# Indexer logits of the sparse attention: from one float32 matmul to three float32r matmuls on split operands

A Trainium2 kernel in raw Bass, reviewed for correctness before it was run.

## The reference

~~~python
import jax, jax.numpy as jnp
from jax import lax
import numpy as np
D_MODEL = 2048
BATCH = 1
SEQ = 256
DEPTH = 1
RMS_EPS = 1e-6
ATTN_HEADS = 16
ATTN_HEAD_DIM = 128
Q_LORA = 512
KV_LORA = 256
IDX_HEADS = 16
IDX_DIM = 64
INDEX_TOPK = 256
Q_BLOCK = 128
SSM_EXPAND = 2
SSM_INNER = SSM_EXPAND * D_MODEL
SSM_HEAD_DIM = 64
SSM_HEADS = SSM_INNER // SSM_HEAD_DIM
SSM_GROUPS = 8
SSM_HEADS_PER_GROUP = SSM_HEADS // SSM_GROUPS
SSM_STATE = 128
SSM_CONV = 4
SSM_CONV_DIM = SSM_INNER + 2 * SSM_GROUPS * SSM_STATE
SSM_CHUNK = 256
PEER_HEADS = 8
PEER_NKEYS = 128
PEER_EXPERTS = PEER_NKEYS * PEER_NKEYS
PEER_KEY_DIM = 128
PEER_TOPK = 16
PEER_BLOCK = 128
IN_WIDTHS = (Q_LORA, KV_LORA, IDX_DIM, IDX_HEADS, SSM_INNER, SSM_CONV_DIM, SSM_HEADS, D_MODEL, D_MODEL)
IN_WIDTH = sum(IN_WIDTHS)
IN_OFFSETS = tuple(int(o) for o in np.cumsum(IN_WIDTHS)[:-1])
kernel_name = "hybrid_dsa_mamba2_peer_block"
def rms_norm(x, g):
    xf = x.astype(jnp.float32)
    y = xf * lax.rsqrt(jnp.mean(xf * xf, axis=-1, keepdims=True) + RMS_EPS)
    return (y * g.astype(jnp.float32)).astype(x.dtype)
def to_blocks(a, blk):
    b, s = a.shape[:2]
    return a.reshape(b, s // blk, blk, *a.shape[2:]).swapaxes(0, 1)
def from_blocks(a):
    nb, b, blk = a.shape[:3]
    return a.swapaxes(0, 1).reshape(b, nb * blk, *a.shape[3:])
def sparse_attention(q, k, v, q_idx, k_idx, w_idx):
    b, s = q.shape[:2]
    k_top = min(INDEX_TOPK, s // 4)
    n_blk = s // Q_BLOCK
    s_pos = jnp.arange(s)
    scale = ATTN_HEAD_DIM ** -0.5
    idx_scale = IDX_DIM ** -0.5
    def block(args):
        t0, qb, qib, wib = args
        t_pos = t0 + jnp.arange(Q_BLOCK)
        logits = jnp.einsum('bqhd,bsd->bqhs', qib, k_idx)
        score = jnp.einsum('bqhs,bqh->bqs', jax.nn.relu(logits), wib).astype(jnp.float32) * idx_scale
        causal = s_pos[None, :] <= t_pos[:, None]
        score = jnp.where(causal[None], score, -jnp.inf)
        _, sel = lax.top_k(score, k_top)
        kg = jax.vmap(lambda kk, ii: kk[ii])(k, sel)
        vg = jax.vmap(lambda vv, ii: vv[ii])(v, sel)
        att = jnp.einsum('bqhd,bqkhd->bqhk', qb, kg).astype(jnp.float32) * scale
        valid = sel <= t_pos[None, :, None]
        att = jnp.where(valid[:, :, None, :], att, -jnp.inf)
        p = jax.nn.softmax(att, axis=-1).astype(vg.dtype)
        return jnp.einsum('bqhk,bqkhd->bqhd', p, vg)
    t0s = jnp.arange(n_blk) * Q_BLOCK
    out = lax.map(block, (t0s, to_blocks(q, Q_BLOCK), to_blocks(q_idx, Q_BLOCK), to_blocks(w_idx, Q_BLOCK)))
    return from_blocks(out)
def ssd_scan(xs, dt, a_neg, bm, cm):
    b, s = xs.shape[:2]
    pad = (-s) % SSM_CHUNK
    n_c = (s + pad) // SSM_CHUNK
    def chunks(a):
        a = jnp.pad(a, [(0, 0), (0, pad)] + [(0, 0)] * (a.ndim - 2))
        return a.reshape(b, n_c, SSM_CHUNK, *a.shape[2:]).swapaxes(0, 1)
    causal = jnp.tril(jnp.ones((SSM_CHUNK, SSM_CHUNK), bool))
    def step(state, inp):
        xc, dtc, bc, cc = inp
        cum = jnp.cumsum(dtc * a_neg, axis=1)
        diff = cum[:, :, None, :] - cum[:, None, :, :]
        decay = jnp.exp(jnp.where(causal[None, :, :, None], diff, -jnp.inf))
        cb = jnp.repeat(jnp.einsum('btgn,bsgn->btsg', cc, bc), SSM_HEADS_PER_GROUP, axis=-1)
        y_intra = jnp.einsum('btsh,bshp->bthp', cb * decay * dtc[:, None, :, :], xc)
        ch = jnp.repeat(cc, SSM_HEADS_PER_GROUP, axis=2)
        bh = jnp.repeat(bc, SSM_HEADS_PER_GROUP, axis=2)
        y_inter = jnp.einsum('bthn,bhpn->bthp', ch, state) * jnp.exp(cum)[..., None]
        w_end = jnp.exp(cum[:, -1:, :] - cum) * dtc
        new_state = state * jnp.exp(cum[:, -1, :])[:, :, None, None] + jnp.einsum('bsh,bshn,bshp->bhpn', w_end, bh, xc)
        return new_state, y_intra + y_inter
    state0 = jnp.zeros((b, SSM_HEADS, SSM_HEAD_DIM, SSM_STATE), jnp.float32)
    _, y = lax.scan(step, state0, (chunks(xs), chunks(dt), chunks(bm), chunks(cm)))
    return y.swapaxes(0, 1).reshape(b, n_c * SSM_CHUNK, SSM_HEADS, SSM_HEAD_DIM)[:, :s]
def mamba2_mixer(z, xbc, dt_raw, conv_w, conv_b, dt_bias, a_log, d_skip, g_ssm):
    b, s = z.shape[:2]
    xbc = lax.conv_general_dilated(xbc, conv_w[:, None, :], window_strides=(1,), padding=[(SSM_CONV - 1, 0)],
                                   dimension_numbers=('NWC', 'WIO', 'NWC'), feature_group_count=SSM_CONV_DIM) + conv_b
    xbc = jax.nn.silu(xbc)
    xs, bm, cm = jnp.split(xbc, [SSM_INNER, SSM_INNER + SSM_GROUPS * SSM_STATE], axis=-1)
    xs = xs.reshape(b, s, SSM_HEADS, SSM_HEAD_DIM).astype(jnp.float32)
    bm = bm.reshape(b, s, SSM_GROUPS, SSM_STATE).astype(jnp.float32)
    cm = cm.reshape(b, s, SSM_GROUPS, SSM_STATE).astype(jnp.float32)
    dt = jax.nn.softplus(dt_raw.astype(jnp.float32) + dt_bias.astype(jnp.float32))
    a_neg = -jnp.exp(a_log.astype(jnp.float32))
    y = ssd_scan(xs, dt, a_neg, bm, cm)
    y = y + d_skip.astype(jnp.float32)[:, None] * xs
    y = y.reshape(b, s, SSM_INNER) * jax.nn.silu(z.astype(jnp.float32))
    yg = y.reshape(b, s, SSM_GROUPS, SSM_INNER // SSM_GROUPS)
    yg = yg * lax.rsqrt(jnp.mean(yg * yg, axis=-1, keepdims=True) + RMS_EPS)
    y = yg.reshape(b, s, SSM_INNER) * g_ssm.astype(jnp.float32)
    return y.astype(z.dtype)
def peer_ffn(h, w_peer_q, peer_keys, peer_u, peer_v):
    b, s, _ = h.shape
    q = (h @ w_peer_q).reshape(b, s, PEER_HEADS, 2, PEER_KEY_DIM)
    sc = jnp.einsum('bshcd,hckd->bshck', q, peer_keys).astype(jnp.float32)
    s1, i1 = lax.top_k(sc[..., 0, :], PEER_TOPK)
    s2, i2 = lax.top_k(sc[..., 1, :], PEER_TOPK)
    cand_s = (s1[..., :, None] + s2[..., None, :]).reshape(b, s, PEER_HEADS, PEER_TOPK * PEER_TOPK)
    cand_i = (i1[..., :, None] * PEER_NKEYS + i2[..., None, :]).reshape(b, s, PEER_HEADS, PEER_TOPK * PEER_TOPK)
    top_s, pos = lax.top_k(cand_s, PEER_TOPK)
    eid = jnp.take_along_axis(cand_i, pos, axis=-1)
    gate = jax.nn.softmax(top_s, axis=-1).astype(h.dtype)
    def block(args):
        hb, eb, gb = args
        u = peer_u[eb]
        act = jax.nn.gelu(jnp.einsum('bthkd,btd->bthk', u, hb), approximate=False)
        vv = peer_v[eb]
        return jnp.einsum('bthk,bthkd->btd', gb * act, vv)
    out = lax.map(block, (to_blocks(h, PEER_BLOCK), to_blocks(eid, PEER_BLOCK), to_blocks(gate, PEER_BLOCK)))
    return from_blocks(out)
def hybrid_layer(x, g_norm1, w_in, g_cq, g_ckv, w_uq, w_ukv, g_qn, g_kn, w_iq, w_o_attn,
                 conv_w, conv_b, dt_bias, a_log, d_skip, g_ssm, w_o_ssm, w_out,
                 g_norm2, w_peer_q, peer_keys, peer_u, peer_v):
    b, s, _ = x.shape
    h = rms_norm(x, g_norm1)
    proj = h @ w_in
    c_q, c_kv, k_idx, w_idx, z, xbc, dt_raw, gate_a, gate_b = jnp.split(proj, IN_OFFSETS, axis=-1)
    cq = rms_norm(c_q, g_cq)
    ckv = rms_norm(c_kv, g_ckv)
    q = rms_norm((cq @ w_uq).reshape(b, s, ATTN_HEADS, ATTN_HEAD_DIM), g_qn)
    kv = (ckv @ w_ukv).reshape(b, s, ATTN_HEADS, 2 * ATTN_HEAD_DIM)
    k = rms_norm(kv[..., :ATTN_HEAD_DIM], g_kn)
    v = kv[..., ATTN_HEAD_DIM:]
    q_idx = (cq @ w_iq).reshape(b, s, IDX_HEADS, IDX_DIM)
    attn = sparse_attention(q, k, v, q_idx, k_idx, w_idx * IDX_HEADS ** -0.5)
    y_a = attn.reshape(b, s, ATTN_HEADS * ATTN_HEAD_DIM) @ w_o_attn
    y_b = mamba2_mixer(z, xbc, dt_raw, conv_w, conv_b, dt_bias, a_log, d_skip, g_ssm) @ w_o_ssm
    mixed = jax.nn.sigmoid(gate_a) * y_a + jax.nn.sigmoid(gate_b) * y_b
    x = x + mixed @ w_out
    x = x + peer_ffn(rms_norm(x, g_norm2), w_peer_q, peer_keys, peer_u, peer_v)
    return x
def setup_inputs(seed: int = 0) -> dict:
    key = jax.random.key(seed)
    ks = jax.random.split(key, 26)
    L = DEPTH
    f32 = jnp.float32
    def nrm(k, shape, fan_in):
        return jax.random.normal(k, shape, f32) * (fan_in ** -0.5)
    def gain(k, n):
        return 1.0 + 0.02 * jax.random.normal(k, (L, n), f32)
    dt0 = jnp.exp(jax.random.uniform(ks[13], (L, SSM_HEADS), f32, minval=float(np.log(1e-3)), maxval=float(np.log(1e-1))))
    return {
        "x": jax.random.normal(ks[0], (BATCH, SEQ, D_MODEL), f32),
        "g_norm1": gain(ks[1], D_MODEL),
        "w_in": nrm(ks[2], (L, D_MODEL, IN_WIDTH), D_MODEL),
        "g_cq": gain(ks[3], Q_LORA),
        "g_ckv": gain(ks[4], KV_LORA),
        "w_uq": nrm(ks[5], (L, Q_LORA, ATTN_HEADS * ATTN_HEAD_DIM), Q_LORA),
        "w_ukv": nrm(ks[6], (L, KV_LORA, ATTN_HEADS * 2 * ATTN_HEAD_DIM), KV_LORA),
        "g_qn": gain(ks[7], ATTN_HEAD_DIM),
        "g_kn": gain(ks[8], ATTN_HEAD_DIM),
        "w_iq": nrm(ks[9], (L, Q_LORA, IDX_HEADS * IDX_DIM), Q_LORA),
        "w_o_attn": nrm(ks[10], (L, ATTN_HEADS * ATTN_HEAD_DIM, D_MODEL), ATTN_HEADS * ATTN_HEAD_DIM),
        "conv_w": nrm(ks[11], (L, SSM_CONV, SSM_CONV_DIM), SSM_CONV),
        "conv_b": 0.02 * jax.random.normal(ks[12], (L, SSM_CONV_DIM), f32),
        "dt_bias": dt0 + jnp.log(-jnp.expm1(-dt0)),
        "a_log": jnp.log(jax.random.uniform(ks[14], (L, SSM_HEADS), f32, minval=1.0, maxval=16.0)),
        "d_skip": 1.0 + 0.1 * jax.random.normal(ks[15], (L, SSM_HEADS), f32),
        "g_ssm": gain(ks[16], SSM_INNER),
        "w_o_ssm": nrm(ks[17], (L, SSM_INNER, D_MODEL), SSM_INNER),
        "w_out": nrm(ks[18], (L, D_MODEL, D_MODEL), D_MODEL),
        "g_norm2": gain(ks[19], D_MODEL),
        "w_peer_q": nrm(ks[20], (L, D_MODEL, PEER_HEADS * 2 * PEER_KEY_DIM), D_MODEL),
        "peer_keys": nrm(ks[21], (L, PEER_HEADS, 2, PEER_NKEYS, PEER_KEY_DIM), PEER_KEY_DIM),
        "peer_u": nrm(ks[22], (L, PEER_EXPERTS, D_MODEL), D_MODEL),
        "peer_v": nrm(ks[23], (L, PEER_EXPERTS, D_MODEL), PEER_HEADS),
    }
def reference(x, g_norm1, w_in, g_cq, g_ckv, w_uq, w_ukv, g_qn, g_kn, w_iq, w_o_attn,
              conv_w, conv_b, dt_bias, a_log, d_skip, g_ssm, w_o_ssm, w_out,
              g_norm2, w_peer_q, peer_keys, peer_u, peer_v):
    for layer in range(DEPTH):
        x = hybrid_layer(x, g_norm1[layer], w_in[layer], g_cq[layer], g_ckv[layer], w_uq[layer], w_ukv[layer],
                         g_qn[layer], g_kn[layer], w_iq[layer], w_o_attn[layer],
                         conv_w[layer], conv_b[layer], dt_bias[layer], a_log[layer], d_skip[layer], g_ssm[layer],
                         w_o_ssm[layer], w_out[layer], g_norm2[layer], w_peer_q[layer], peer_keys[layer],
                         peer_u[layer], peer_v[layer])
    return x
_drawn_inputs = setup_inputs
def setup_inputs(seed=0):
    import zlib
    import numpy as np
    out = dict(_drawn_inputs(seed))
    spreads = {}
    factors = {'g_cq': 3.142,
     'g_ckv': 5.605,
     'g_qn': 6.281,
     'g_kn': 7.519,
     'g_ssm': 16.726,
     'conv_b': 3.958,
     'g_norm2': 7.468}
    for name, (base, spread) in spreads.items():
        noise = np.random.default_rng([zlib.crc32(name.encode()), seed]).standard_normal(out[name].shape)
        drawn = base * np.exp(spread * noise) if base else spread * noise
        out[name] = __import__('jax').numpy.asarray(drawn.astype(out[name].dtype))
    for name, factor in factors.items():
        out[name] = (out[name] * factor).astype(out[name].dtype)
    return out
~~~

## The kernel before

This version passed the check below.

Parts that the change does not touch are left out, as marked.

~~~python
from contextlib import ExitStack
import concourse.bass as bass
from concourse import mybir
ALU = mybir.AluOpType
ACT = mybir.ActivationFunctionType
AX = mybir.AxisListType
F32 = mybir.dt.float32
F32R = mybir.dt.float32r
I32 = mybir.dt.int32
U32 = mybir.dt.uint32
P = 128
BANK = 512
PIECE_KC = 2
RING = 4
AHEAD = RING - 1
GATHERS = 8
EARLY = 4
NEG = -1.0e30
FAR = 3.0e38
TAKEN = -3.4e38
EPS = 1e-6
RSQRT_MAGIC = float(0x5F3759DF)
# ... lines 23 to 41 left out
def hybrid_block(nc, x, g_norm1, w_in, g_cq, g_ckv, w_uq, w_ukv, g_qn, g_kn, w_iq, w_o_attn,
                 conv_w, conv_b, dt_bias, a_log, d_skip, g_ssm, w_o_ssm, w_out,
                 g_norm2, w_peer_q, peer_keys, peer_u, peer_v, out):
    T, D = x.shape[1], x.shape[2]
    NT = T // P
    KC = D // P
    QL, KVL = g_cq.shape[1], g_ckv.shape[1]
    HD = g_qn.shape[1]
    HEADS = w_uq.shape[2] // HD
    IDXH = 16
    IDXD = w_iq.shape[2] // IDXH
    TOPK = T // 4
    SH = dt_bias.shape[1]
    INNER = g_ssm.shape[1]
    SG = 8
    GH = SH // SG
    SHD = INNER // SH
    CONVD = conv_w.shape[2]
    CC = CONVD // P
    XC = INNER // P
    TAPS = conv_w.shape[1]
    PH = peer_keys.shape[1]
    NK = peer_keys.shape[3]
    PK = 16
# ... lines 66 to 75 left out
    KP = KC // PIECE_KC
# ... lines 77 to 79 left out
    J = 4
    J_P = 2 + 2 + KP
    n_ya = n_attn + J * J_P
    n_ssm = n_ya + 4 * KP
    G_P = 4 * KP
# ... lines 85 to 110 left out
    COLS = 5 * CC + KC + XC + (QL + KVL) // P + 2 + KC
# ... lines 112 to 114 left out
    rq_i = sb("rq_i", [P, 16], I32)
    rq_a = sb("rq_a", [P, 16])
    ss = sb("ss", [P, 16])
    rstd = sb("rstd", [P, 16])
    per_head = sb("per_head", [P, 5, SH])
    da_split = sb("da_split", [P, 4, SH], F32R)
    r_act = top[0]
    act_hi = sb("act_hi", [P, KC, T], F32R)
    act_lo = sb("act_lo", [P, KC, T], F32R)
    w_raw = sb("w_raw", [P, RING, PIECE_KC, BANK])
    w_hi = sb("w_hi", [P, RING, PIECE_KC, BANK], F32R)
    w_lo = sb("w_lo", [P, RING, PIECE_KC, BANK], F32R)
    conv_g = sb("conv_g", [P, TAPS + 1, 4])
    r_bc = top[0]
    bc_t = sb("bc_t", [P, 2 * SG, T])
    r_after_bc = top[0]
    attn_hi = sb("attn_hi", [P, HEADS, T], F32R)
    attn_lo = sb("attn_lo", [P, HEADS, T], F32R)
    r_after_attn = top[0]
    cqt_hi = sb("cqt_hi", [P, QL // P, T], F32R)
    cqt_lo = sb("cqt_lo", [P, QL // P, T], F32R)
    ckvt_hi = sb("ckvt_hi", [P, KVL // P, T], F32R)
    ckvt_lo = sb("ckvt_lo", [P, KVL // P, T], F32R)
    r_qi = top[0]
    qi_t = sb("qi_t", [P, IDXH * IDXD // P, T])
    r_after_qi = top[0]
    ki_t = sb("ki_t", [P, T])
    score = sb("score", [P, NT, T])
    relu = sb("relu", [P, 2, NT, T])
    causal = sb("causal", [P, NT, T])
    keep_c = sb("keep_c", [P, 3 * P])
    keep = sb("keep", [P, 3 * P])
    m8 = sb("m8", [P, 8])
    sq = sb("sq", [P, 8, HD])
    prob = sb("prob", [P, 4, 3 * P])
    row_max = sb("row_max", [P, 4, NT])
    row_sum = sb("row_sum", [P, 4, NT])
    row_inv = sb("row_inv", [P, 4, NT])
    widx = sb("widx", [P, NT, IDXH])
    r_attn_end = top[0]
    top[0] = r_qi
    q_raw = sb("q_raw", [P, NT, 4, HD])
    prob_t = sb("prob_t", [P, 2, 3 * P])
    assert top[0] <= r_after_qi
    top[0] = r_attn_end
    kv_raw = sb("kv_raw", [P, NT, 4, 2 * HD])
    q_t = sb("q_t", [P, 4, T])
    k_t = sb("k_t", [P, 4, T])
    top[0] = r_after_bc
    x_sb = sb("x_sb", [P, NT, D])
    x_junk = sb("x_junk", [P, D])
    rows = sb("rows", [P, 3, P])
    cqn = sb("cqn", [P, NT, QL])
    assert top[0] <= r_after_attn
    top[0] = r_attn_end
    ckvn = sb("ckvn", [P, NT, KVL])
    kidx2 = sb("kidx2", [P, NT, 2, IDXD])
    sp = sb("sp", [P, 8, NT * SH])
    x_junk2 = sb("x_junk2", [P, D])
    top[0] = r_after_bc
    gate_b = sb("gate_b", [P, NT, D])
    yb = sb("yb", [P, NT, D])
    ya = sb("ya", [P, NT, D])
    r_after_y = top[0]
    gate_a = sb("gate_a", [P, NT, BANK // 2])
    bc_g = sb("bc_g", [P, 2, T])
    per_head_g = sb("per_head_g", [P, 5, GH])
    da_g = sb("da_g", [P, 4, GH], F32R)
    gain_g = sb("gain_g", [P, 4])
    mix_t = sb("mix_t", [P, GH, 3 * P])
    x_ch = sb("x_ch", [P, 4, T])
    x_tok = sb("x_tok", [P, NT, BANK])
    top[0] -= 2 * 4 * 4 * T
    y_skip = sb("y_skip", [P, NT, BANK])
    top[0] += 4 * NT * BANK
    z_act = sb("z_act", [P, NT, BANK])
    yt_hi = sb("yt_hi", [P, 4, T], F32R)
    yt_lo = sb("yt_lo", [P, 4, T], F32R)
    top[0] = r_after_y
    x1 = sb("x1", [P, NT, D])
    r_keys = top[0]
    keys = sb("keys", [P, 2 * PH, P])
    top[0] = r_keys
    h2 = sb("h2", [P, NT, D])
# ... lines 199 to 236 left out
    with ExitStack() as ctx:
        def sem(name):
            return ctx.enter_context(nc.semaphore(name))
        acc = [ctx.enter_context(nc.psum_tensor(f"acc{i}", [P, 2, BANK], F32)) for i in "AB"]
        A, B = acc
        small = ctx.enter_context(nc.psum_tensor("small", [P, 2, BANK], F32))
        pair_d = ctx.enter_context(nc.psum_tensor("pair_d", [P, 2, BANK], F32))
        raw_landed = [sem(f"raw_landed{i}") for i in range(RING)]
        hi_split = sem("hi_split")
        lo_split = sem("lo_split")
        w_used = sem("w_used")
        acc_free_act = sem("acc_free_act")
        acc_free_dve = sem("acc_free_dve")
        small_full = sem("small_full")
        small_free_act = sem("small_free_act")
        small_free_dve = sem("small_free_dve")
        turned_hi = sem("turned_hi")
        rows_landed = sem("rows_landed")
        x_landed = [sem(f"x_landed{t}") for t in range(NT)]
        steps_landed = sem("steps_landed")
        consts = sem("consts")
        pool_step = sem("pool_step")
        dve_step = sem("dve_step")
        dve_passed = sem("dve_passed")
        pool_passed = sem("pool_passed")
        x_squared = sem("x_squared")
        x_rstd = sem("x_rstd")
        xn_ready = sem("xn_ready")
        squared = sem("squared")
        sp_in = sem("sp_in")
        sp_exp = sem("sp_exp")
        da_ready = sem("da_ready")
        da_hi = sem("da_hi")
        da_lo = sem("da_lo")
        relu_used = sem("relu_used")
        conv_g_ready = sem("conv_g_ready")
        conv_biased = sem("conv_biased")
        conv_done = sem("conv_done")
        conv_act = sem("conv_act")
        sq_used = sem("sq_used")
        qn_ready = sem("qn_ready")
        masked = sem("masked")
        exped = sem("exped")
        probs = sem("probs")
        heads_full = sem("heads_full")
        group_ready = sem("group_ready")
        cb_full = sem("cb_full")
        mixed_t = sem("mixed_t")
        skip_ready = sem("skip_ready")
        y_full = sem("y_full")
        y_taken = sem("y_taken")
        y_gated = sem("y_gated")
        y_squared = sem("y_squared")
        yn_ready = sem("yn_ready")
        yb_ready = sem("yb_ready")
        gated_a = sem("gated_a")
# ... lines 293 to 313 left out
        J_AD = 3
        J_U, J_ACT, J_DVE = 12, 4, 8
        sf_act_j, sf_dve_j = IDXH, U_first + 4 + 1
        U_ssm = U_attn + J * J_U
        G_U, G_ACT, G_DVE = 12, 10, 2
# ... lines 319 to 328 left out
        N_CONSTS = 7
        CQ_AT = (4, 5)
        FIRST_TOP = KP
        TOP_TICKS = 3
        X1_AT = (4, 5)
        SCORES_AT = 0
        UNIT_ROWS = 2 * PK
# ... lines 336 to 427 left out
        def _(pool):
# ... lines 429 to 457 left out
            taps = columns[:, 0:(TAPS + 1) * CC].rearrange("p (k c) -> p k c", c=CC)
            pool.wait_ge(small_free_dve, 1)
            with pool.Fori(0, J) as j:
                pool.wait_ge(acc_free_dve, j * J_AD + af_dve_j)
                pool.tensor_copy(conv_g[:, :, :], taps[:, :, bass.ds(j * 4 + XC, 4)]).then_inc(conv_g_ready, 1)
            pool.wait_ge(steps_landed, 48)
            pool.wait_ge(da_lo, 1)
            pool.wait_ge(small_free_dve, sf_dve_j)
            steps.mark(pool.tensor_copy(per_head[:, 4, :], steps_bc[:, 2, :]))
            steps.wait()
            pool.wait_ge(conv_act, 4)
            pool.wait_ge(acc_free_act, af_act_g)
            pool.memset(yb[:, :, :], 0.0).then_inc(yb_ready, 1)
            bc_pairs = bc_t[:, :, :].rearrange("p (k g) t -> p k g t", k=2)
            with pool.Fori(0, SG) as g:
                pool.wait_ge(small_free_dve, g * G_DVE + sf_dve_g)
                pool.tensor_copy(conv_g[:, :, :], taps[:, :, bass.ds(g * 4, 4)]).then_inc(group_ready, 1)
                pool.tensor_copy(bc_g[:, :, :], bc_pairs[:, :, bass.ds(g, 1), :].rearrange("p k g t -> p k (g t)")).then_inc(group_ready, 1)
# ... lines 476 to 480 left out
                for t in range(NT):
                    pool.tensor_tensor(y_skip[:, t, :].rearrange("p (h c) -> p h c", c=SHD),
                                       x_tok[:, t, :].rearrange("p (h c) -> p h c", c=SHD),
                                       per_head_g[:, 4, :].unsqueeze(2).broadcast_to([P, GH, SHD]),
                                       ALU.mult).then_inc(skip_ready, 1)
                pool.wait_ge(acc_free_act, g * 2 + (af_act_g + 2))
                ya_cols = ya[:, :, bass.ds(g * (BANK // 2), BANK // 2)]
                pool.tensor_tensor(ya_cols, ya_cols, gate_a[:, :, :], ALU.mult).then_inc(gated_a, 1)
            pool.wait_ge(gated_a, SG)
            for d in range(4):
# ... lines 491 to 494 left out
                pool.tensor_tensor(ya[:, :, cols], ya[:, :, cols], yb[:, :, cols], ALU.add).then_inc(mixed, 1)
            pool.wait_ge(small_free_dve, sf_dve_l)
            pool.wait_ge(acc_free_dve, af_dve_l)
            for t in range(NT):
                pool.dma_start(x1[:, t, :], x[0, t * P:(t + 1) * P, :]).then_inc(late_landed[0], 16)
            pool.dma_start(keys[:, :, :], peer_keys[0].rearrange("h c k d -> k (h c) d")).then_inc(late_landed[1], 16)
            pool.dma_start(gain2[:, :], g_norm2[0:1, :].broadcast_to([P, D])).then_inc(late_landed[2], 16)
            pool.wait_ge(small_free_dve, sf_dve_l + 8)
            for t in range(NT):
                pool.memset(sc[t][:, 2 * PH:2 * PH + 2, :], 0.0).then_inc(sc_padded, 1)
# ... lines 505 to 527 left out
        def _(act):
# ... lines 529 to 574 left out
            c_cqg = 5 * CC + KC + XC
            act.wait_ge(small_free_dve, 1)
            for r in range(2):
                turn_hi(U_turn_x + r, (U_turn_x + r) % 2, act_hi, g1, 2 * r)
            for n in range(AHEAD):
                split(At(n))
            for n in range(2 * KP + 4):
                tick(At(n))
                if n + 2 < KP:
                    turn_hi(U_turn_x + n + 2, (U_turn_x + n) % 2, act_hi, g1, 2 * (n + 2))
                if n == KP - 1:
                    done(act, At(n))
                    for t in range(NT):
                        act.activation(sq_flat[:, t * BANK:t * BANK + QL], A[:, t, 0:QL], ACT.Square,
                                       accum_out=ss[:, t:t + 1]).then_inc(squared, 1)
                if n - KP in CQ_AT:
                    r = CQ_AT.index(n - KP)
                    turn_hi(U_first + r, (U_first + r) % 2, cqt_hi, columns[:, c_cqg:c_cqg + 4], 2 * r)
                if n == 2 * KP - 1:
                    done(act, At(n))
                    act.wait_ge(acc_free_dve, 1)
                    for t in range(NT):
                        act.activation(sq_flat[:, t * BANK:t * BANK + KVL], B[:, t, 0:KVL], ACT.Square,
                                       accum_out=ss[:, t:t + 1]).then_inc(squared, 1)
                if n == n_idx:
                    act.wait_ge(sp_in, 1)
                    act.activation(sp[:, 2, :], sp[:, 1, :], ACT.Exp).then_inc(sp_exp, 1)
                    act.wait_ge(steps_landed, 48)
                    act.activation(sp[:, 7, 0:SH], steps_bc[:, 1, :], ACT.Exp).then_inc(sp_exp, 1)
                if n in (n_idx + 1, n_idx + 3):
                    b = (n - n_idx) // 2
                    done(act, At(n))
                    act.activation(qi_t[:, 4 * b:4 * b + 4, :].rearrange("p c t -> p (c t)"),
                                   (A, pair_d)[b][:, :, :].rearrange("p b n -> p (b n)"),
                                   ACT.Copy).then_inc(acc_free_act, 1)
            turn_hi(U_first + 2, U_first % 2, ckvt_hi, columns[:, c_cqg + 4:c_cqg + 6], 0)
            for h in range(IDXH):
                full(U_idx + h)
                if h >= 2:
                    act.wait_ge(relu_used, h - 1)
                act.activation(relu[:, h % 2].rearrange("p t s -> p (t s)"), small[:, (U_idx + h) % 2, :],
                               ACT.Relu).then_inc(small_free_act, 1)
                if h == 13:
                    act.wait_ge(da_ready, 1)
                    act.activation(da_split[:, 0:2, :], sp[:, 6, :].rearrange("p (t h) -> p t h", t=NT),
                                   ACT.Copy).then_inc(da_hi, 1)
            for k in range(2):
                tick(At(n_attn + k))
            q_gain, k_gain = columns[:, c_cqg + 6:c_cqg + 7], columns[:, c_cqg + 7:c_cqg + 8]
            with act.Fori(0, J) as j:
                def at(k):
                    return At(n_attn + k, j, J_P)
                def use(k):
                    return j * J_U + (U_attn + k)
                done(act, at(1))
                act.wait_ge(acc_free_dve, j * J_AD + (af_dve_j - 1))
                act.activation(sq_flat[:, :], B[:, :, :].rearrange("p t n -> p (t n)"), ACT.Square).then_inc(squared, 1)
                act.activation(q_raw[:, :, :, :].rearrange("p t h d -> p (t h d)"),
                               B[:, :, :].rearrange("p t n -> p (t n)"), ACT.Copy).then_inc(acc_free_act, 1)
                for k in range(2):
                    tick(at(2 + k))
# ... lines 636 to 642 left out
                    act.activation(kv_raw[:, :, 2 * k:2 * k + 2, :].rearrange("p t h d -> p t (h d)"),
                                   (A if k == 0 else B)[:, :, :], ACT.Copy).then_inc(acc_free_act, 1)
                for k, (dst, gain) in enumerate(((q_t, q_gain), (q_t, q_gain), (k_t, k_gain), (k_t, k_gain))):
                    if k % 2 == 0:
# ... lines 647 to 649 left out
                    act.activation(dst[:, 2 * (k % 2):2 * (k % 2) + 2, :].rearrange("p h t -> p (h t)"),
                                   small[:, k % 2, :], ACT.Copy, scale=gain).then_inc(small_free_act, 1)
                for h in range(4):
                    if h % 2 == 0:
# ... lines 654 to 672 left out
            for k in range(4 * KP):
                if k >= 2:
                    tick(At(n_ya + k))
                if k % KP == KP - 1:
                    b = k // KP
                    done(act, At(n_ya + k))
                    act.activation(ya[:, :, b * BANK:(b + 1) * BANK],
                                   (B, A)[b % 2][:, :, :], ACT.Copy).then_inc(acc_free_act, 1)
            act.wait_ge(acc_free_dve, af_dve_y)
            for c in range(4):
                act.activation(bc_t[:, 4 * c:4 * c + 4, :], bc_t[:, 4 * c:4 * c + 4, :], ACT.Silu).then_inc(conv_act, 1)
            with act.Fori(0, SG) as g:
# ... lines 685 to 709 left out
                for t in range(NT):
                    full(use(8 + t))
                    act.activation(x_tok[:, t, :], small[:, t, :], ACT.Copy).then_inc(small_free_act, 1)
                for k in range(6, 8):
                    tick(at(KP + k))
                done(act, at(2 * KP - 1))
                act.activation(z_act[:, :, :], A[:, :, :], ACT.Silu).then_inc(acc_free_act, 1)
                tick(at(2 * KP))
                for t in range(NT):
# ... lines 719 to 730 left out
                act.activation(gate_b[:, :, bass.ds(g * half, half)], B[:, :, half:BANK],
                               ACT.Sigmoid).then_inc(acc_free_act, 1)
                for k in range(1, 8):
                    tick(at(3 * KP + k))
            for r in range(2):
                turn_hi(U_late + r, r % 2, act_hi, None, 2 * r)
            for n in range(4 * KP):
# ... lines 738 to 741 left out
                if b == 1 and k < 2:
                    for r in (2 * k, 2 * k + 1):
                        full(U_late + 8 + r)
                        act.activation(keys_t[:, 4 * r:4 * r + 4, :].rearrange("p c k -> p (c k)"),
                                       small[:, r % 2, :], ACT.Copy).then_inc(small_free_act, 1)
                if b and k in X1_AT:
                    x1_turn(2 * (b - 1) + X1_AT.index(k))
# ... lines 749 to 756 left out
            def query_scores(b):
                for t in range(NT):
                    full(U_late + 20 + NT * b + t)
                    act.activation(sc[t][:, 4 * b:4 * b + 4, :].rearrange("p c k -> p (c k)"),
                                   small[:, t, :], ACT.Copy, scale=rstd[:, t:t + 1]).then_inc(small_free_act, 1)
            for n in range(4 * KP):
                b, k = n // KP, n % KP
# ... lines 764 to 776 left out
                if k == KP - 1:
                    done(act, At(n_pq + n))
                    act.activation(qp[:, b % 2].rearrange("p c t -> p (c t)"),
                                   (A if b % 2 == 0 else B)[:, :, :].rearrange("p b n -> p (b n)"),
                                   ACT.Copy).then_inc(acc_free_act, 1)
            query_scores(3)
            act.wait_ge(small_free_act, sf_act_l + 4 + 4 * NT)
# ... lines 784 to 797 left out
        def _(dve):
            steps = Steps(dve, dve_step)
            def split(at):
# ... lines 801 to 803 left out
                dve.tensor_tensor(w_lo[:, slot, :, 0:w], w_raw[:, slot, :, 0:w], w_hi[:, slot, :, 0:w].bitcast(F32),
                                  ALU.subtract).then_inc(lo_split, 1)
            def tick(at):
                if at.per or at.k + AHEAD < n_all:
                    split(at.plus(AHEAD))
            def step(instruction):
                steps.mark(instruction)
                steps.wait()
# ... lines 812 to 820 left out
            RSQRT_STEPS = 3 + 3 * 3
# ... lines 822 to 836 left out
            CONV_STEPS = 4 * (TAPS - 2)
            def turn_lo(count, bank, hi, lo, gain, first):
                dve.wait_ge(turned_hi, count)
                for i in range(2):
                    ins = dve.scalar_tensor_tensor(
                        lo[:, first + i, :], small[:, bank, i * T:(i + 1) * T],
                        1.0 if gain is None else gain[:, first + i:first + i + 1],
                        hi[:, first + i, :].bitcast(F32), ALU.mult, ALU.subtract)
                ins.then_inc(small_free_dve, 1)
            dve.wait_ge(x_landed[0], 16)
            step(dve.tensor_tensor_reduce(x_junk[:, :], x_sb[:, 0, :], x_sb[:, 0, :], 1.0, 0.0, ALU.mult,
# ... lines 848 to 852 left out
            dve.wait_ge(small_full, 1)
            dve.tensor_copy(columns[:, :], small[:, 0, 0:COLS]).then_inc(small_free_dve, 1)
            dve.wait_ge(small_free_dve, 1)
            g1 = columns[:, 5 * CC:5 * CC + KC]
            c_cqg = 5 * CC + KC + XC
# ... lines 858 to 868 left out
                    for t in range(NT):
                        ins = dve.tensor_scalar(cqn[:, t, :], A[:, t, 0:QL], rstd[:, t:t + 1], None, ALU.mult)
                    ins.then_inc(acc_free_dve, 1)
                if n - KP in CQ_AT:
                    r = CQ_AT.index(n - KP)
                    turn_lo(8 + r + 1, (U_first + r) % 2, cqt_hi, cqt_lo, columns[:, c_cqg:c_cqg + 4], 2 * r)
                if n == 2 * KP - 1:
                    dve.wait_ge(squared, 2 * NT)
                    rsqrt(NT, KVL)
                    for t in range(NT):
                        dve.tensor_scalar(ckvn[:, t, :], B[:, t, 0:KVL], rstd[:, t:t + 1], None, ALU.mult)
                    for t in range(NT):
                        dve.tensor_copy(kidx2[:, t], B[:, t, KVL:KVL + IDXD].unsqueeze(1).broadcast_to([P, 2, IDXD]))
                    for t in range(NT):
                        ins = dve.tensor_scalar(widx[:, t, :], B[:, t, KVL + IDXD:KVL + IDXD + IDXH],
                                                IDXH ** -0.5 * IDXD ** -0.5, None, ALU.mult)
                    ins.then_inc(acc_free_dve, 1)
                    dve.wait_ge(steps_landed, 48)
                    for t in range(NT):
                        steps.mark(dve.tensor_tensor(sp[:, 0, t * SH:(t + 1) * SH], B[:, t, IN2 - SH:IN2], steps_bc[:, 0, :], ALU.add))
                    steps.wait()
                    dve.tensor_scalar(sp[:, 1, :], sp[:, 0, :], -1.0, None, ALU.mult).then_inc(acc_free_dve, 1)
                    dve.wait_ge(acc_free_dve, 3)
                    dve.tensor_tensor(sp[:, 1, :], sp[:, 1, :], sp[:, 0, :], ALU.min).then_inc(sp_in, 1)
            turn_lo(11, U_first % 2, ckvt_hi, ckvt_lo, columns[:, c_cqg + 4:c_cqg + 6], 0)
            dve.wait_ge(small_full, U_first + 4)
            dve.tensor_copy(ki_t[:, :], small[:, (U_first + 3) % 2, 0:T]).then_inc(small_free_dve, 1)
            def softplus(h):
                if h == 0:
                    dve.wait_ge(sp_exp, 2)
                    step(dve.tensor_scalar(sp[:, 3, :], sp[:, 2, :], 2.0, None, ALU.add))
                    step(dve.reciprocal(sp[:, 3, :], sp[:, 3, :]))
                    step(dve.tensor_tensor(sp[:, 3, :], sp[:, 3, :], sp[:, 2, :], ALU.mult))
                if h == 1:
                    step(dve.tensor_tensor(sp[:, 4, :], sp[:, 3, :], sp[:, 3, :], ALU.mult))
                    step(dve.tensor_scalar(sp[:, 5, :], sp[:, 4, :], 1.0 / 17, None, ALU.mult))
                if 2 <= h <= 8:
                    step(dve.scalar_tensor_tensor(sp[:, 5, :], sp[:, 5, :], 1.0 / (19 - 2 * h), sp[:, 4, :],
                                                  ALU.add, ALU.mult))
                if h == 9:
                    step(dve.scalar_tensor_tensor(sp[:, 5, :], sp[:, 5, :], 1.0, sp[:, 3, :], ALU.add, ALU.mult))
                    step(dve.tensor_scalar(sp[:, 5, :], sp[:, 5, :], 2.0, None, ALU.mult))
                    step(dve.tensor_scalar(sp[:, 0, :], sp[:, 0, :], 0.0, None, ALU.max))
                if h == 10:
                    dt = per_head[:, 2:4, :].rearrange("p t h -> p (t h)")
                    step(dve.tensor_tensor(dt, sp[:, 5, :], sp[:, 0, :], ALU.add))
                    for t in range(NT):
                        ins = dve.scalar_tensor_tensor(sp[:, 6, t * SH:(t + 1) * SH], sp[:, 7, 0:SH], -1.0,
                                                       per_head[:, 2 + t, :], ALU.mult, ALU.mult)
                    ins.then_inc(da_ready, 1)
            for h in range(IDXH):
# ... lines 920 to 934 left out
            dve.tensor_tensor(da_split[:, 2:4, :], sp[:, 6, :].rearrange("p (t h) -> p t h", t=NT),
                              da_split[:, 0:2, :].bitcast(F32), ALU.subtract).then_inc(da_lo, 1)
            dve.wait_ge(small_full, U_cum + 1)
            dve.tensor_scalar(per_head[:, 0:2, :].rearrange("p t h -> p (t h)"), small[:, U_cum % 2, 0:NT * SH], -1.0, None,
                              ALU.mult).then_inc(small_free_dve, 1)
            dve.wait_ge(relu_used, IDXH)
            dve.wait_ge(consts, N_CONSTS)
            step(dve.tensor_tensor(score[:, :, :], score[:, :, :], causal[:, :, :], ALU.min))
# ... lines 943 to 951 left out
            with dve.Fori(0, J) as j:
# ... lines 953 to 964 left out
                rsqrt(16, HD)
                dve.wait_ge(acc_free_act, j * 3 + (af_act_j + 3))
                for t in range(NT):
                    dve.tensor_tensor(kv_raw[:, t, :, 0:HD], kv_raw[:, t, :, 0:HD],
# ... lines 969 to 974 left out
                def copy_turned(h):
                    dve.wait_ge(small_full, use(8 + h) + 1)
                    dve.tensor_copy(prob_t[:, h % 2, :], small[:, h % 2, 0:3 * P]).then_inc(small_free_dve, 1)
                for pair in range(2):
                    for h in (2 * pair, 2 * pair + 1):
                        dve.wait_ge(small_full, use(4 + h) + 1)
                        for t, (a, b) in enumerate(((0, P), (P, 3 * P))):
                            ins = dve.scalar_tensor_tensor(prob[:, h, a:b], small[:, h % 2, a:b],
                                                           rstd[:, 4 * t + h:4 * t + h + 1], keep[:, a:b],
                                                           ALU.mult, ALU.add)
                        ins.then_inc(small_free_dve, 1)
                        dve.wait_ge(small_free_dve, j * J_DVE + (sf_dve_j + h + 1))
                        for t, (a, b) in enumerate(((0, P), (P, 3 * P))):
                            steps.mark(dve.tensor_reduce(row_max[:, h, t:t + 1], prob[:, h, a:b], AX.X, ALU.max))
# ... lines 989 to 1004 left out
                for r in range(2):
                    dve.wait_ge(turned_hi, j * 2 + (T_j + r + 1))
                    heads = bass.ds(j * 4 + 2 * r, 2)
                    dve.tensor_tensor(attn_lo[:, heads, :], A[:, r, :].rearrange("p (h t) -> p h t", h=2),
                                      attn_hi[:, heads, :].bitcast(F32), ALU.subtract).then_inc(acc_free_dve, 1)
                conv_taps(bc_t, pair_d, j * 4 + 4, j * 4)
                tick(at(J_P))
# ... lines 1012 to 1015 left out
            with dve.Fori(0, SG) as g:
# ... lines 1017 to 1035 left out
                dve.wait_ge(y_full, g + 1)
                dve.wait_ge(acc_free_act, g * 2 + (af_act_g + 1))
                for t in range(NT):
                    dve.wait_ge(skip_ready, g * NT + (t + 1))
                    dve.tensor_tensor(y_skip[:, t, :], y_skip[:, t, :], pair_d[:, t, :], ALU.add).then_inc(y_taken, 1)
                for t in range(NT):
                    dve.wait_ge(y_taken, g * NT + (t + 1))
# ... lines 1043 to 1135 left out
            TOP_STEPS = 1 + (2 + 4 + 2 + 2) + 2 + (1 + 2 + 1 + 1) + 2 + 1 + 2 + 2 + 2
# ... lines 1137 to 1203 left out
        def _(pe):
            def piece(at, width, acc_out, hi, lo, kc, first, last, channels):
# ... lines 1206 to 1226 left out
                ins.then_inc(w_used, 1)
            def pieces(at, which, width, acc_out, channels=False):
                for k in which:
                    piece(at.plus(k), width, acc_out, act_hi, act_lo, PIECE_KC * k, k == 0, k == KP - 1, channels)
# ... lines 1231 to 1242 left out
            n_vec = COLS - 4 * CC
            transpose_to(small[:, 0, 4 * CC:COLS], rows[0:n_vec, 2, :], n_vec).then_inc(small_full, 1)
            pe.wait_ge(xn_ready, NT)
            def turn_x(r):
                if r >= 1:
                    pe.wait_ge(small_free_dve, r)
                turn((U_turn_x + r) % 2, x_sb, 2 * r)
            turn_x(0)
            turn_x(1)
            for k in range(KP):
                pe.wait_ge(small_free_dve, U_turn_x + k + 1)
                pieces(At(0), range(k, k + 1), QL, A)
                if k + 2 < KP:
                    turn_x(k + 2)
            for k in range(KP):
                pieces(At(KP), range(k, k + 1), IN2, B)
                if k in CQ_AT:
                    if k == CQ_AT[0]:
                        pe.wait_ge(acc_free_dve, 1)
                    r = CQ_AT.index(k)
                    turn((U_first + r) % 2, cqn, 2 * r)
            pe.wait_ge(small_free_dve, S0_dve + 2)
            for b, o in ((0, A), (1, pair_d)):
                for k in range(2):
                    piece(At(n_idx + 2 * b + k), BANK, o, cqt_hi, cqt_lo, 2 * k, k == 0, k == 1, True)
            pe.wait_ge(acc_free_dve, 3)
            turn((U_first + 2) % 2, ckvn, 0)
            for t in range(NT):
                ins = transpose_to(small[:, (U_first + 3) % 2, t * P:(t + 1) * P],
                                   kidx2[:, t].rearrange("p a d -> p (a d)"))
            ins.then_inc(small_full, 1)
            pe.wait_ge(small_free_dve, S0_dve + 4)
            pe.wait_ge(acc_free_act, 2)
            for h in range(IDXH):
                half = slice(IDXD * (h % 2), IDXD * (h % 2) + IDXD)
                if h >= 2:
                    pe.wait_ge(small_free_act, h - 1)
                for t in range(NT):
                    ins = pe.matmul(small[:, (U_idx + h) % 2, t * T:(t + 1) * T], qi_t[half, h // 2, t * P:(t + 1) * P],
                                    ki_t[half, :], start=True, stop=True)
                ins.then_inc(small_full, 1)
            pe.wait_ge(small_free_act, IDXH)
            pe.wait_ge(da_lo, 1)
            cum = small[:, U_cum % 2, 0:NT * SH].rearrange("p (t h) -> p t h", t=NT)
            pe.matmul(cum[:, 0, :], cum_rhs0[:, 0, :], da_split[:, 0, :], start=True, stop=False)
            pe.matmul(cum[:, 0, :], cum_rhs0[:, 0, :], da_split[:, 2, :], start=False, stop=True)
            pe.matmul(cum[:, 1, :], cum_rhs0[:, 1, :], da_split[:, 0, :], start=True, stop=False)
            pe.matmul(cum[:, 1, :], cum_rhs0[:, 1, :], da_split[:, 2, :], start=False, stop=False)
            pe.matmul(cum[:, 1, :], cum_rhs0[:, 0, :], da_split[:, 1, :], start=False, stop=False)
            pe.matmul(cum[:, 1, :], cum_rhs0[:, 0, :], da_split[:, 3, :], start=False, stop=True).then_inc(small_full, 1)
            with pe.Fori(0, J) as j:
                def at(k):
                    return At(n_attn + k, j, J_P)
                def act_free(n):
                    pe.wait_ge(small_free_act, j * J_ACT + (sf_act_j + n))
                def dve_free(n):
                    pe.wait_ge(small_free_dve, j * J_DVE + (sf_dve_j + n))
                def bc(first, n=1):
                    pieces(at(4), range(first, first + n), BANK, pair_d, True)
                def turn_pair(src, k):
                    for i in range(2):
                        for t in range(NT):
                            ins = transpose_to(small[:, k % 2, i * T + t * P:i * T + (t + 1) * P],
                                               src[:, t, 2 * (k % 2) + i, 0:HD])
                    ins.then_inc(small_full, 1)
                def scores(h):
                    o = small[:, h % 2, :]
                    pe.matmul(o[:, 0:P], q_t[:, h, 0:P], k_t[:, h, 0:P], start=True, stop=True)
                    pe.matmul(o[:, P:3 * P], q_t[:, h, P:2 * P], k_t[:, h, :], start=True, stop=True).then_inc(small_full, 1)
                def turn_probs(h):
                    pe.wait_ge(probs, j * 4 + (h + 1))
# ... lines 1314 to 1317 left out
                def weigh(r):
# ... lines 1319 to 1324 left out
                    ins.then_inc(heads_full, 1)
                pe.wait_ge(acc_free_act, j * 3 + af_act_j)
                for k in range(2):
                    piece(at(k), BANK, B, cqt_hi, cqt_lo, 2 * k, k == 0, k == 1, False)
                pe.wait_ge(acc_free_dve, j * J_AD + (af_dve_j - 1))
                piece(at(2), BANK, A, ckvt_hi, ckvt_lo, 0, True, True, False)
                pe.wait_ge(acc_free_act, j * 3 + (af_act_j + 1))
                piece(at(3), BANK, B, ckvt_hi, ckvt_lo, 0, True, True, False)
                dve_free(0)
# ... lines 1334 to 1363 left out
                weigh(1)
            pe.wait_ge(small_free_dve, sf_dve_g)
            with pe.Fori(0, 2) as d:
                for b, o in ((0, B), (1, A)):
                    pe.wait_ge(acc_free_act, d * 2 + af_act_y)
                    if b:
                        pe.wait_ge(acc_free_dve, af_dve_y)
                    for k in range(KP):
                        piece(At(n_ya + b * KP + k, d, 2 * KP), BANK, o, attn_hi, attn_lo, 2 * k, k == 0, k == KP - 1, False)
            with pe.Fori(0, SG) as g:
                def at(k):
                    return At(n_ssm + k, g, G_P)
                def act_free(n):
                    pe.wait_ge(small_free_act, g * G_ACT + (sf_act_g + n))
                pe.wait_ge(acc_free_act, g * 2 + af_act_g)
                pe.wait_ge(acc_free_dve, g * 5 + (af_dve_g - 2))
                pieces(at(0), range(KP), BANK, B, True)
# ... lines 1381 to 1383 left out
                pe.matmul(pair_d[:, 0, 2 * P:3 * P], bc_g[:, 0, P:2 * P], bc_g[:, 1, P:2 * P], start=True,
                          stop=True).then_inc(cb_full, 1)
                pe.wait_ge(small_free_dve, g * G_DVE + sf_dve_g)
                for k in range(KP):
                    pieces(at(KP), range(k, k + 1), BANK, A)
                    for i in ((2 * k, 2 * k + 1) if k < 4 else ()):
# ... lines 1390 to 1398 left out
                        pe.matmul(o[:, 2 * P:3 * P], ident_r[:, :], future_r[:, :], start=False,
                                  stop=True).then_inc(small_full, 1)
                    if k == 5:
                        pe.wait_ge(conv_act, g + (4 + 1))
# ... lines 1403 to 1420 left out
                pieces(at(2 * KP), range(6, 8), BANK, B)
                pe.wait_ge(small_free_dve, g * G_DVE + (sf_dve_g + 2))
                for d, o in enumerate((A, B, A, pair_d)):
                    if d < 2:
                        pe.wait_ge(acc_free_act, g * 2 + (af_act_g + 1 + d))
                    if d == 2:
                        pe.wait_ge(acc_free_dve, g * 5 + (af_dve_g + 2))
                    for k in range(2):
                        piece(at(3 * KP + 2 * d + k), BANK, o, yt_hi, yt_lo, 2 * k, k == 0, k == 1, False)
            def turn_merged(r):
                pe.wait_ge(mixed, r // 2 + 1)
                if r >= 2:
                    pe.wait_ge(small_free_dve, sf_dve_l + r - 1)
                turn(r % 2, ya, 2 * r)
            def turn_keys(r):
# ... lines 1436 to 1492 left out
_INS = ["x", "g_norm1", "w_in", "g_cq", "g_ckv", "w_uq", "w_ukv", "g_qn", "g_kn", "w_iq", "w_o_attn",
        "conv_w", "conv_b", "dt_bias", "a_log", "d_skip", "g_ssm", "w_o_ssm", "w_out",
        "g_norm2", "w_peer_q", "peer_keys", "peer_u", "peer_v"]
_OUTS = [((1, 256, 2048), "float32")]
def kernel(**inputs):
# ... lines 1498 to 1503 left out
    for name in _INS:
        a = _np.ascontiguousarray(inputs[name])
        arrays[f"in_{name}_dram"] = a
        args.append(nc.dram_tensor(f"in_{name}_dram", a.shape, _mybir.dt.from_np(a.dtype), kind="ExternalInput").ap())
    for i, (shape, dtype) in enumerate(_OUTS):
        dt = _mybir.dt.from_np(_np.dtype(dtype))
        args.append(nc.dram_tensor(f"out_{i}_dram", shape, dt, kind="ExternalOutput").ap())
# ... lines 1511 to 1515 left out
~~~

## The change

The change replaces the float32 matmul of the indexer logits by the high/low float32r scheme used for the kernel's large projections. The index queries and keys are each split into a rounded float32r part and a float32r remainder. The logits become hi·hi + hi·lo + lo·hi, accumulated in PSUM. The aim is cheaper TensorE work with near-float32 accuracy, so that the top-k choice stays the same.

~~~diff
--- before.py
+++ after.py
@@ -135,11 +135,12 @@
     cqt_lo = sb("cqt_lo", [P, QL // P, T], F32R)
     ckvt_hi = sb("ckvt_hi", [P, KVL // P, T], F32R)
     ckvt_lo = sb("ckvt_lo", [P, KVL // P, T], F32R)
     r_qi = top[0]
-    qi_t = sb("qi_t", [P, IDXH * IDXD // P, T])
+    qi_hi = sb("qi_hi", [P, IDXH * IDXD // P, T], F32R)
     r_after_qi = top[0]
-    ki_t = sb("ki_t", [P, T])
+    ki_hi = sb("ki_hi", [P, T], F32R)
+    ki_lo = sb("ki_lo", [P, T], F32R)
     score = sb("score", [P, NT, T])
     relu = sb("relu", [P, 2, NT, T])
     causal = sb("causal", [P, NT, T])
     keep_c = sb("keep_c", [P, 3 * P])
@@ -170,8 +171,9 @@
     ckvn = sb("ckvn", [P, NT, KVL])
     kidx2 = sb("kidx2", [P, NT, 2, IDXD])
     sp = sb("sp", [P, 8, NT * SH])
     x_junk2 = sb("x_junk2", [P, D])
+    qi_lo = sb("qi_lo", [P, IDXH * IDXD // P, T], F32R)
     top[0] = r_after_bc
     gate_b = sb("gate_b", [P, NT, D])
     yb = sb("yb", [P, NT, D])
     ya = sb("ya", [P, NT, D])
@@ -264,8 +266,9 @@
         xn_ready = sem("xn_ready")
         squared = sem("squared")
         sp_in = sem("sp_in")
         sp_exp = sem("sp_exp")
+        qi_split = sem("qi_split")
         da_ready = sem("da_ready")
         da_hi = sem("da_hi")
         da_lo = sem("da_lo")
         relu_used = sem("relu_used")
@@ -603,9 +606,9 @@
                     act.activation(sp[:, 7, 0:SH], steps_bc[:, 1, :], ACT.Exp).then_inc(sp_exp, 1)
                 if n in (n_idx + 1, n_idx + 3):
                     b = (n - n_idx) // 2
                     done(act, At(n))
-                    act.activation(qi_t[:, 4 * b:4 * b + 4, :].rearrange("p c t -> p (c t)"),
+                    act.activation(qi_hi[:, 4 * b:4 * b + 4, :].rearrange("p c t -> p (c t)"),
                                    (A, pair_d)[b][:, :, :].rearrange("p b n -> p (b n)"),
                                    ACT.Copy).then_inc(acc_free_act, 1)
             turn_hi(U_first + 2, U_first % 2, ckvt_hi, columns[:, c_cqg + 4:c_cqg + 6], 0)
             for h in range(IDXH):
@@ -889,11 +892,20 @@
                     steps.wait()
                     dve.tensor_scalar(sp[:, 1, :], sp[:, 0, :], -1.0, None, ALU.mult).then_inc(acc_free_dve, 1)
                     dve.wait_ge(acc_free_dve, 3)
                     dve.tensor_tensor(sp[:, 1, :], sp[:, 1, :], sp[:, 0, :], ALU.min).then_inc(sp_in, 1)
+            for b in range(2):
+                dve.wait_ge(acc_free_act, b + 1)
+                blocks = slice(4 * b, 4 * b + 4)
+                dve.tensor_tensor(qi_lo[:, blocks, :].rearrange("p c t -> p (c t)"),
+                                  (A, pair_d)[b][:, :, :].rearrange("p b n -> p (b n)"),
+                                  qi_hi[:, blocks, :].bitcast(F32).rearrange("p c t -> p (c t)"),
+                                  ALU.subtract).then_inc(qi_split, 1)
             turn_lo(11, U_first % 2, ckvt_hi, ckvt_lo, columns[:, c_cqg + 4:c_cqg + 6], 0)
             dve.wait_ge(small_full, U_first + 4)
-            dve.tensor_copy(ki_t[:, :], small[:, (U_first + 3) % 2, 0:T]).then_inc(small_free_dve, 1)
+            step(dve.tensor_copy(ki_hi[:, :], small[:, (U_first + 3) % 2, 0:T]))
+            dve.tensor_tensor(ki_lo[:, :], small[:, (U_first + 3) % 2, 0:T], ki_hi[:, :].bitcast(F32),
+                              ALU.subtract).then_inc(small_free_dve, 1)
             def softplus(h):
                 if h == 0:
                     dve.wait_ge(sp_exp, 2)
                     step(dve.tensor_scalar(sp[:, 3, :], sp[:, 2, :], 2.0, None, ALU.add))
@@ -1271,16 +1283,19 @@
                 ins = transpose_to(small[:, (U_first + 3) % 2, t * P:(t + 1) * P],
                                    kidx2[:, t].rearrange("p a d -> p (a d)"))
             ins.then_inc(small_full, 1)
             pe.wait_ge(small_free_dve, S0_dve + 4)
-            pe.wait_ge(acc_free_act, 2)
+            pe.wait_ge(qi_split, 2)
             for h in range(IDXH):
                 half = slice(IDXD * (h % 2), IDXD * (h % 2) + IDXD)
                 if h >= 2:
                     pe.wait_ge(small_free_act, h - 1)
                 for t in range(NT):
-                    ins = pe.matmul(small[:, (U_idx + h) % 2, t * T:(t + 1) * T], qi_t[half, h // 2, t * P:(t + 1) * P],
-                                    ki_t[half, :], start=True, stop=True)
+                    o = small[:, (U_idx + h) % 2, t * T:(t + 1) * T]
+                    q_hi = qi_hi[half, h // 2, t * P:(t + 1) * P]
+                    pe.matmul(o, q_hi, ki_hi[half, :], start=True, stop=False)
+                    pe.matmul(o, q_hi, ki_lo[half, :], start=False, stop=False)
+                    ins = pe.matmul(o, qi_lo[half, h // 2, t * P:(t + 1) * P], ki_hi[half, :], start=False, stop=True)
                 ins.then_inc(small_full, 1)
             pe.wait_ge(small_free_act, IDXH)
             pe.wait_ge(da_lo, 1)
             cum = small[:, U_cum % 2, 0:NT * SH].rearrange("p (t h) -> p t h", t=NT)
~~~

## The check

The check is the build for the chip, then a run in the instruction-level simulator with its race detector on. The run must end, and the outputs must be finite and agree with the reference within bounds. The ways it can end:

A. it passes
B. a data race: two accesses to the same memory (SBUF, PSUM or DRAM) that nothing orders, a PSUM bank conflict among them
C. a semaphore race: a wait that different increments can meet, or an increment or clear that is not ordered with a wait and can change what the wait sees
D. deadlock or hang: instructions wait on each other for ever, whether the build finds the cycle, the simulator stops, or the run times out
E. NaN or inf turns up in an output or on the way
F. wrong values: finite, but they differ from the reference by more than the check allows
G. a read of memory that was never written or still holds another tile's data, or an access out of bounds
H. the build refuses the kernel: no space, an operand or instruction that the hardware rules do not allow, or a check of the builder such as low-precision accumulation
I. the chip stops the program with an error

## The review, before the run

**PSUM A and pair_d gain a second reader.** ACT copies them to `qi_hi` and increments `acc_free_act` to 1, then 2. DVE now reads the same banks for `qi_lo`, after `dve.wait_ge(acc_free_act, b + 1)`, so ACT and DVE never read one bank at once. For b=0, PE may still be writing `pair_d` or ACT reading it, which are other banks.

The next PE write to either tensor is in the J loop. PE is in order and has passed `pe.wait_ge(qi_split, 2)`. Only the two DVE subtracts increment `qi_split`, once each. The dropped `acc_free_act` wait is implied, because DVE waited for 2 before the second subtract.

**Deadlock.** DVE now blocks before `turn_lo(11, ...)`. The awaited ACT copies need PE pieces n_idx to n_idx+3. These need the weight splits and `S0_dve + 2`, which the cq `turn_lo` calls give earlier. ACT's `sp_in` wait at n_idx is met in DVE's n = 2·KP−1 block. PE's later ckvn and kidx2 transposes do not gate ACT's copies. The start of DVE's tick loop is not shown. With ACT's range of 2·KP+4, every needed split precedes the new wait.

**Keys.** `step(...)` orders the write of `ki_hi` before the DVE read that makes `ki_lo`, which same-engine order alone would not do. `small_free_dve` is still incremented once, on the last reader of the bank. `S0_dve + 4` and later bases therefore hold, and this wait also covers `ki_hi`. The extra `dve_step` comes outside any loop, as the softplus steps do.

**SBUF overlays.**
- `qi_hi` keeps the old 8192 bytes. `q_raw` plus `prob_t` need 4096 + 3072, so the assert holds.
- From `r_attn_end`, ckvn, kidx2, sp and x_junk2 take 2048 + 1024 + 4096 + 8192 = 15360, so `qi_lo` covers 15360 to 23552. kv_raw, q_t and k_t end at 16384, so `qi_lo` shares the last 1024 bytes of `k_t`.
- ACT writes `k_t` only after `small_full` from transposes that PE issues after all indexer matmuls. `q_raw` over `qi_hi` is protected by `done(act, at(1))`, which waits for pieces that PE issues after all indexer matmuls and so, through `qi_split`, after the DVE read too.
- The SSM overlay ends near `r_after_bc` + 86.3 KB, below `qi_lo` at about 92.4 KB. Late expert tensors may overlap it, but their visible loads wait on much later counts.

**Capacity.** `r_act` to `r_after_bc` is about 98.4 KB, and the attention peak above that becomes about 100.6 KB, so 199.0 KB plus the constants. The Trainium skill's SBUF page gives about 208 KiB usable, 212992 bytes. That leaves about 14 KB for constants. The visible ones (columns, per_head, da_split and so on) plus plausible hidden ones come to about 7 to 9 KB. It should fit, though some allocations are not shown.

**Accumulation.** For each t the three matmuls run start/middle/stop back to back. The t=1 start clears the bank's written bits but not t=0's finished data, as the Trainium skill's PSUM page describes; the cum matmuls already rely on that. Reuse of `small` is still guarded by `small_free_act, h - 1`.

**Shapes.** A's [P, 2, 512] flattens to 1024, equal to four blocks of 256. Each DVE op has one PSUM input. Operand halves start at partitions 0 or 64 on both sides.

**Numerics.** Only lo·lo is dropped, the error class already present in cq and q_idx. A flip at the 64-key threshold is improbable. `ki_hi` relies on DVE rounding when it writes F32R. In the shown code the high parts come from ACT.

**Least trusted place.** The float32r matmuls run on 64 rows starting at partition 64. The other float32r matmuls visible use all 128 rows. The old float32 matmul used the same row placement, and no rule shown forbids it for float32r. The SBUF peak comes next.

Chances: A 81%, B 4%, C 1%, D 2%, E 1%, F 4%, G 1%, H 5%, I 1%.

Forecast: A

## The result

The version passed the check.

## Why

The version passed. The orderings below are closed by visible lines or short chains of them; the SBUF total rests partly on allocations that are left out. No earlier try and no ablation is shown, so what each slip would do is reasoning and was not run.

**A and pair_d, now read twice.** ACT copies each to `qi_hi` and increments `acc_free_act`. DVE reads the same tensor only after `dve.wait_ge(acc_free_act, b + 1)`, so the two engines do not meet on a bank. PE writes these tensors again only in the J loop, after its in-order `pe.wait_ge(qi_split, 2)`. Had PE kept `pe.wait_ge(acc_free_act, 2)` in its place, that wait would have covered ACT's copies alone. PE's reads of `qi_lo` would then have rested on the wait just before it, `pe.wait_ge(small_free_dve, S0_dve + 4)`, whose last increment comes from a DVE instruction issued after both `qi_lo` subtracts; `turn_lo` relies on the same in-order cover for its two writes. The wait on `qi_split` states the dependency directly.

**Progress.** On ACT, `act.wait_ge(sp_in, 1)` at `n == n_idx` comes before the copies at n_idx+1 and n_idx+3. On DVE, `.then_inc(sp_in, 1)` comes before the new loop. Had DVE waited for the copies before that increment, ACT would have waited for DVE and DVE for ACT. The new loop also precedes `turn_lo(11, ...)`, whose `turned_hi` comes from an ACT instruction placed after both copies.

**Counts.** The key split adds an instruction, but `small_free_dve` still rises once, on the subtract that reads the bank last. The copy goes through `step`, which orders `ki_hi` before its use as the subtract's operand. A `small_free_dve` increment on the copy as well would have let PE pass `S0_dve + 4` before `ki_lo` was written, and shifted every later base. The query split has its own semaphore, so the `acc_free_dve` bases stay as they were.

**Memory.** `qi_lo` lies 15360 to 23552 bytes past `r_attn_end`, behind `ckvn`, `kidx2`, `sp` and `x_junk2`. Placed at `r_attn_end`, it could have been written by DVE while PE's transposes of `ckvn` were still ahead. It shares its first 1024 bytes with the end of `k_t`, which is filled from transposes that PE issues after the indexer matmuls. The attention layout grows by 8192 bytes at its peak, and the build accepted it.

**Accumulation.** For each `t` the three matmuls run start, middle, stop before the next `t` begins. Both halves share one PSUM bank. If `t = 1` had started before `t = 0` had stopped, its start would have cleared the bank's written bits, and the next term of `t = 0` would have overwritten its sum.

**Numerics.** Of the four partial products only lo·lo is left out, and the output stayed within bounds.

The evidence does not settle how close any score came to the 64-key cut. It does not show whether DVE's float32r write rounds `ki_hi` as ACT's copy rounds `qi_hi`, nor how much SBUF is left. No timing is shown, so a speed gain is unproven.

## On a chip

A chip's float32r rounding on the DVE write, and its products on 64 rows starting at partition 64, are not covered by anything shown. Consecutive heads use different row halves, and the Trainium skill's PSUM page says writes from different row tiles into one bank can collide. Here `(U_idx + h) % 2` gives neighbouring heads different banks, so the code answers that concern; no chip run is shown.

## The review in hindsight

The forecast of a pass was right. The deciding step was following the second reader of A and pair_d in both directions: DVE behind ACT through `acc_free_act`, then PE's later writes behind DVE through `qi_split`. Computing byte offsets also helped. It found the real 1024-byte overlap of `qi_lo` with `k_t` and looked for the chain that orders it, where it could have assumed the buffers disjoint.

The least trusted place, float32r operands starting at partition 64, was accepted by build and simulator. The capacity estimate rested on guessed sizes for allocations that are left out, and the review said so.

One gap is real. Even and odd heads use different row halves of the array, and the review did not check that their outputs go to different banks. The expression `small[:, (U_idx + h) % 2, ...]` shows that they do. The remark on DVE rounding into `ki_hi` stayed open, and a pass within tolerance does not close it.

## What to carry to other kernels

When one matmul becomes several on split operands, list every reader the split adds to the source PSUM bank, and check that the waits before the consumer and before the bank's next write cover all of them. Where later waits count a release semaphore, check that added readers do not add increments unless every later base is recomputed, and that the increment comes after every read it stands for. Run each accumulation group from start to stop before another matmul with `start=True` in the same bank and quadrant. For an overlaid buffer, compute byte ranges against each layout that shares the space, and name the chain that orders each overlap.
